# A change to a kernel

A Trainium2 kernel in raw Bass. Each change is traced through the code before it is run; then its result is given, and at the end why.

## The inputs

From the reference program:

~~~python
D_MODEL = 1024
BATCH = 1
SEQ = 1024
DEPTH = 1
CTX_LEN = 256
GRID_W = 64
GLA_HEADS = 4
GLA_DK = 128
GLA_DV = 256
GLA_KW = GLA_HEADS * GLA_DK
GLA_VW = GLA_HEADS * GLA_DV
GATE_RANK = 16
GATE_NORM = 16.0
CHUNK = 64
ROPE_BASE = 10000.0
POOL_WINDOWS = (2, 4, 8, 16)
POOL_GROUPS = 4
POOL_W = D_MODEL
POOL_GW = POOL_W // POOL_GROUPS
EPS = 1e-6
IN_SPLITS = (GLA_KW, GLA_KW, GLA_VW, GLA_VW, GATE_RANK, GATE_RANK, POOL_W, POOL_W, D_MODEL, D_MODEL)
D_IN = 2 * GLA_KW + 2 * GLA_VW + 2 * GATE_RANK + 2 * POOL_W + 2 * D_MODEL
HEAD_DIM = 64
ATT_W = D_MODEL // 2
NA_HEADS = ATT_W // HEAD_DIM
NA_ROWS_MAX = 8
NA_COLS = 16
NA_QCOLS = 16
SG_W = D_MODEL // 4
SG_GROUPS = 4
SG_CHUNK = 128
CV_W = D_MODEL // 4
CV_GROUPS = 4
CV_KERNEL = 31
MIX_W = ATT_W + SG_W + CV_W
N_IN = 3 * ATT_W + 2 * SG_W + 2 * CV_W
D_FF = 256 * ((8 * D_MODEL // 3 + 255) // 256)
FFN_KERNEL = 3
NEG_INF = -1e30
_drawn_inputs = setup_inputs
def setup_inputs(seed=0):
    out = dict(first_inputs(seed))
    for name, value in second_inputs(seed + 1).items():
        if name != "x":
            out[name + "_2"] = value
    return out
def setup_inputs(seed=0):
    import zlib
    import numpy as np
    out = dict(_drawn_inputs(seed))
    spreads = {}
    factors = {'b_mod': 4.782,
     'ctx_2': 3.207,
     'norm1_g_2': 5.269,
     'na_rpb_2': 7.679,
     'sg_norm_g_2': 8.0,
     'sg_norm_b_2': 23.446,
     'sg_b_2': 4.878,
     'cv_b_2': 64.0,
     'cv_norm_g_2': 57.01,
     'cv_norm_b_2': 177.796,
     'norm2_g_2': 3.541,
     'ffn_conv_b_2': 23.086}
    for name, (base, spread) in spreads.items():
        noise = np.random.default_rng([zlib.crc32(name.encode()), seed]).standard_normal(out[name].shape)
        drawn = base * np.exp(spread * noise) if base else spread * noise
        out[name] = __import__('jax').numpy.asarray(drawn.astype(out[name].dtype))
    for name, factor in factors.items():
        out[name] = (out[name] * factor).astype(out[name].dtype)
    return out
~~~

## The kernel

This version passes the check below. Parts that the changes do not touch are left out, as marked.

~~~python
from contextlib import ExitStack
import concourse.bass as bass
from concourse import mybir
F32 = mybir.dt.float32
F32R = mybir.dt.float32r
I32 = mybir.dt.int32
ACT = mybir.ActivationFunctionType
ALU = mybir.AluOpType
P = 128
D = 1024
KT = D // P
T = 1024
C = 256
TA = T + C
H = 512
EPS = 1e-6
HEADS, DK, DV = 4, 128, 256
CH = 128
NC = TA // CH
NCX = T // CH
# ... lines 21 to 26 left out
GROUPS = FT // 2
TAPS = 31
# ... lines 29 to 42 left out
    count, first = 0, []
# ... lines 44 to 61 left out
_COLS = [("norm_g", 8), ("b_mod", 24), ("gla_g", 2), ("pool_scale", 8), ("final_g", 8),
         ("ada_b", 48), ("norm1_g", 8), ("norm2_g", 8), ("sg_g", 2), ("sg_b", 2), ("cv_w", 2 * TAPS),
         ("cv_b", 2), ("cv_g", 2), ("cv_nb", 2), ("ff_w", 3 * FT), ("ff_b", FT), ("final_g2", 8)]
COL = {}
_at = 0
for _name, _n in _COLS:
    COL[_name] = _at
    _at += _n
NCOL = _at
def build(nc, modt, modw, cond, crow, cols, mats, tabs, hmask, inv, sgb, xT, ctxT, ctx2T, wall, wup, sgw, bias,
          out):
    ctx = ExitStack()
    with ctx:
# ... lines 75 to 83 left out
            n = (n + 31) // 32 * 32
            assert offset % 32 == 0 and offset + n <= nc.sbuf_usable_end, (name, offset + n)
            return nc.alloc_sbuf_tensor_at(name, shape, dt, offset=offset), offset + n
# ... lines 87 to 95 stand in the diff
        gain = keep("gain", [P, 2, KT])
        shift = keep("shift", [P, 2, KT])
        scale_b = keep("scale_b", [P, KT])
        cc = keep("cc", [P, KT, 2])
        mat = keep("mat", [P, 4, P])
        mod_sum = keep("mod_sum", [P, 2, 4])
        one = keep("one", [P, 1])
        tick = keep("tick", [P, 1])
        epsc = keep("epsc", [P, 1])
        eps2 = keep("eps2", [P, 1])
        both_gain = keep("both_gain", [P, KT])
# ... lines 107 to 112 stand in the diff
        g = ctx.enter_context(nc.psum_tensor("g", [P, 6, H], F32))
        proj_d = dram("proj_d", [T_POOL, P, TA])
        w_in = [sem("w_in0"), sem("w_in1")]
# ... lines 116 to 156 left out
        pt_d = dram("pt_d", [NCX, P, H])
        qi_d = dram("qi_d", [NCX, P, 1024])
# ... lines 159 to 292 left out
        KB = 1024
# ... lines 294 to 303 left out
        zcs, a = at("zcs", [P, 8, T], z_at)
        hpad, a = at("hpad", [P, 2, T + TAPS - 1], a)
        vsq, b = at("vsq", [P, NCX, C], a)
        vtok, c_ = at("vtok", [P, NCX, 256], b)
        sgw_sb, c_ = at("sgw_sb", [P, 4, P], c_)
        sgb_sb, _ = at("sgb_sb", [P, 2, P], c_)
# ... lines 310 to 319 left out
        heads_out = [at("ao0", [P, T], c_)[0], at("ao1", [P, T], z_at + 8 * KB)[0]]
# ... lines 321 to 327 left out
        kept_in, _ = at("kept_in", [P, 4, T], arena + 32 * KB)
        heads_in, _ = at("heads_in", [P, 3, T], arena + 96 * KB)
# ... lines 330 to 344 left out
        z_cv = sem("z_cv")
# ... lines 346 to 348 left out
        y_pe = sem("y_pe")
        y_act = sem("y_act")
        y_dve = sem("y_dve")
        sg_in = sem("sg_in")
# ... lines 353 to 371 left out
        at_ao = sem("at_ao")
# ... lines 373 to 405 left out
        def pe_tile(pe, t0, i=None, tiles=0, units=0, xhi=None, xlo=None, ready=(), between=None, begin=0):
# ... lines 407 to 409 left out
            for n in range(UNIT[t0 + 1] - u0):
# ... lines 411 to 413 left out
                first, last = pe_unit(pe, b, xhi, xlo, tokens, range(KT), range(0, 1024, P), bank,
# ... lines 415 to 417 left out
                last.then_inc(unit_done, 1)
# ... lines 419 to 483 left out
        def view(x, first, *dims):
            return bass.AP(x.tensor, x.offset + first, [x.ap[0]] + [list(d) for d in dims])
# ... lines 486 to 495 left out
        CHUNKS = [NCX, NCX + 1] + list(range(NCX))
# ... lines 497 to 506 left out
        def _(sp):
# ... lines 508 to 512 left out
            def first_weight(t):
                sp.dma_start(w_raw[:, t, :], wall[t]).then_inc(w_in[t], 16)
            mod_pair(0)
            sp.dma_start(col[:, :], cols).then_inc(const_in, 16)
# ... lines 517 to 530 left out
            def weights(first, last):
                with sp.Fori(first, last) as i:
                    for b in range(2):
                        sp.wait_ge(w_split, i * 2 + (b - 1))
                        sp.dma_start(w_raw[:, b, :], wall2[i, b]).then_inc(w_in[b], 16)
            def weight(t):
                sp.wait_ge(w_split, t - 1)
                sp.dma_start(w_raw[:, t % 2, :], wall[t]).then_inc(w_in[t % 2], 16)
            def p_load(p):
                c, b, more = CHUNKS[p], p % 2, CHUNKS[p] < NCX
                if p >= 2:
                    sp.wait_ge(p_kt, p - 1)
                    sp.wait_ge(p_vtr, p)
                    if CHUNKS[p - 1] < NCX:
# ... lines 545 to 618 left out
            for c in range(NCX):
                u_store(8 + c)
                if c + F_BUFS < NCX:
# ... lines 622 to 627 left out
            weights(T_POOL // 2 + 1, (T_PAIR + 5) // 2)
            weight(T_PAIR + 5)
            bias6 = bias.rearrange("r c (i j) q k -> r c i j q k", j=2)
# ... lines 631 to 637 stand in the diff
                i, k = s // 16, s % 16
                if s + 4 < STEPS:
                    sp.wait_ge(at_sc, s + 1)
# ... lines 641 to 645 left out
                if s == 44:
# ... lines 647 to 650 left out
                    sp.dma_start(kept_in[:, :, :], cs_d.rearrange("t p n -> p t n")).then_inc(kept_back, 16)
# ... lines 652 to 656 left out
                if s == 50:
                    sp.wait_ge(at_sp, 12)
                    sp.wait_ge(kept_out, 144)
                    sp.dma_start(heads_in[:, :, :], ao_d.rearrange("t p n -> p t n")).then_inc(kept_back, 16)
            weights((T_W2 + 7) // 2, NT // 2)
            sp.wait_ge(w_split, NT - 2)
            sp.dma_start(w_raw[:, 0, :], wall[NT - 1]).then_inc(w_in[0], 16)
# ... lines 664 to 680 left out
        def _(pool):
            def split(b, high, raw):
                pool.wait_ge(w_in[b], raw)
                nc.gpsimd.tensor_tensor(w_hi[:, b, :], w_raw[:, b, :], one[:, 0:1].to_broadcast([P, 1024]),
                                        ALU.mult).then_inc(w_high, 1)
                pool.wait_ge(w_high, high + 1)
                nc.gpsimd.tensor_tensor(w_lo[:, b, :], w_raw[:, b, :], w_hi[:, b, :],
# ... lines 688 to 693 left out
            def split_pairs(first, last):
                with pool.Fori(first, last) as i:
# ... lines 696 to 698 left out
            with pool.Fori(1, HALVES) as i:
                for b in range(2):
                    pool.wait_ge(w_high, i * 2 + (b + 2))
                    nc.gpsimd.tensor_tensor(w_lo[:, b, :], w_raw[:, b, :], w_hi[:, b, :],
# ... lines 703 to 766 left out
        def _(act):
# ... lines 768 to 800 left out
            def mod_rows(p):
# ... lines 802 to 804 left out
                act.activation(mod_row[:, p % 2, :], g[0:2, 4 + p % 2, 0:2 * P], ACT.Copy).then_inc(cond_ready, 1)
            def weight_high(t):
                act.wait_ge(w_in[t % 2], 16 * (t // 2) + 16)
                act.wait_ge(w_begun, t)
                act.activation(w_hi[:, t % 2, :], w_raw[:, t % 2, :], ACT.Copy).then_inc(w_high, 1)
# ... lines 810 to 849 left out
            act.activation(start_root, g[:, 2, 0:C], ACT.Sqrt, bias=epsc[:, 0:1]).then_inc(std_ready, 1)
# ... lines 851 to 856 left out
            def load_weight(t):
                act.wait_ge(w_split, t - 1)
                act.dma_start(w_raw[:, t % 2, :], wall[t]).then_inc(w_in[t % 2], 16)
# ... lines 860 to 883 left out
            def f_kept(c, l):
                b, m = c % 2, 1 << l
                act.wait_ge(f_rec, REC * c + 2 if l == 0 else rec(c, l - 1, 4))
                act.activation(inner(lq[:, l + 1], m), inner(bq[:, :, :], m), ACT.Copy).then_inc(f_cpy, 1)
                if l == 0:
                    act.activation(outer(bk[:, :, :], m), outer(kc[:, b], m), ACT.Copy)
                    act.activation(inner(lk[:, l], m), inner(kc[:, b], m), ACT.Copy).then_inc(f_cpy, 1)
                else:
                    act.wait_ge(f_rec, rec(c, l - 1, 5))
                    act.activation(inner(lk[:, l], m), inner(bk[:, :, :], m), ACT.Copy).then_inc(f_cpy, 1)
# ... lines 894 to 897 left out
            def p_last(p):
# ... lines 899 to 909 left out
                act.dma_start(kt_d[c].rearrange("p (a n) -> p a n", n=C), kt_at(b)).then_inc(p_out[b], 16)
            def p_chunk(p):
# ... lines 912 to 940 left out
                if more:
# ... lines 942 to 946 left out
                    for d in range(2):
                        act.activation(qi[:, d, :, 64 * d:64 * d + 64], bq[:, :, 64 * d:64 * d + 64],
                                       ACT.Copy).then_inc(f_cpy, 1)
# ... lines 950 to 999 left out
            def q_high(grp):
# ... lines 1001 to 1003 left out
                for n in (2 * grp, 2 * grp + 1):
                    act.activation(dh[:, grp % 2, n % 2, :], qd[:, n, :], ACT.Copy).then_inc(q_dh, 1)
# ... lines 1006 to 1037 left out
            def o_head(h, root, squares_too):
# ... lines 1039 to 1044 left out
                for v in range(2):
                    act.wait_ge(o_n, h * 2 + (v + 2))
                    act.activation(ah[:, h * 2 + v, :], oall[:, h * 2 + v, :], ACT.Copy).then_inc(o_h, 1)
# ... lines 1048 to 1068 left out
            def a_high(i, b, load):
                act.wait_ge(a_m, i * 2 + (b + 3))
                act.activation(bh[:, i * 2 + b, :], mix[:, i * 2 + b, :], ACT.Copy).then_inc(a_mh, 1)
# ... lines 1072 to 1130 left out
            def pair_k_high(n, part, src):
                tok = unit_tokens(part)
                for j in range(2):
                    act.activation(packed_k[n % 2][j][head_rows(j), tok], src[head_rows(j), 0:tok.stop - tok.start],
                                   ACT.Copy, scale=0.125).then_inc(at_hi, 1)
            def pair_q_high(n, part, src):
                for j in range(2):
                    act.activation(by_row(packed_q[n % 2][j][head_rows(j), :], part),
                                   by_block(src[head_rows(j), :]), ACT.Copy).then_inc(at_hi, 1)
            def pair_values(n, part, src, free):
                tok = unit_tokens(part)
                act.activation(values[n % 2][:, tok], src[:, 0:tok.stop - tok.start], ACT.Copy).then_inc(free, 1)
# ... lines 1143 to 1156 left out
            def branch_half(n, v):
                t, u = CV_ORDER[v], UNIT[T_CV] + 4 * n + v
                act.wait_ge(unit_done, u + 1)
                act.activation(zcs[:, t, half_of(n)], pb[u % 2][:, :],
                               ACT.Copy if t < 2 else ACT.Sigmoid if t < 4 else ACT.Gelu_apprx_tanh)\
# ... lines 1162 to 1171 left out
            act.dma_start(sgw_sb[:, :, :], sgw).then_inc(sg_in, 16)
            act.dma_start(sgb_sb[:, :, :], sgb).then_inc(sg_in, 16)
# ... lines 1174 to 1179 left out
            act.activation(ctx_root[:, :], g[:, 2, 0:C], ACT.Sqrt, bias=epsc[:, 0:1]).then_inc(std_ready, 1)
            for t in range(4):
                read_out(T_SG + t, zcs[:, 4 + t, :], ACT.Gelu_apprx_tanh)
# ... lines 1183 to 1185 left out
                        act.activation(xh[:, k, T:TA], ctx_raw[:, k, :], ACT.Identity,
                                       bias=modc[:, 24 + k:25 + k]).then_inc(xh_ready, 1)
            def pair_unit(u):
# ... lines 1189 to 1215 stand in the diff
            v.then_inc(y_act, 1)
            pair_values(0, 2, pair_unit(u_v + 2), bank_free[u_v % 2])
            for n in range(2):
                pair_q_high(0, n, pair_unit(u_q + n))
            queries_across(0)
            act.wait_ge(z_dve, 1)
# ... lines 1222 to 1230 stand in the diff
                           ACT.Sqrt, bias=epsc[:, 0:1]).then_inc(z_act, 1)
            def at_exp(s):
                b = s % 2
                act.wait_ge(at_nm, s + 1)
                act.activation(pr[:, b, 0:HL], pr[:, b, 0:HL], ACT.Exp, bias=tiny[:, b, 2:3],
                               accum_out=tiny[:, b, 3:4])
                act.activation(pr[:, b, HL:HL + C], pb[b][:, 0:C], ACT.Exp,
                               bias=tiny[:, b, 2:3], accum_out=tiny[:, b, 4:5]).then_inc(at_ex, 1)
            def at_heads(s):
# ... lines 1240 to 1243 left out
                act.activation(at_tokens(br, bc)(heads_out[i % 2][:, :]),
                               g[:, 4, P:2 * P].rearrange("p (r c) -> p r c", c=16), ACT.Copy)\
                   .then_inc(at_ao, 1)
                if s % 16 == 15 and i < 3:
                    act.wait_ge(at_ao, s // 2 + 1)
                    act.wait_ge(kept_out, 96 + 16 * i)
                    act.dma_start(ao_d[i], heads_out[i % 2][:, :]).then_inc(kept_out, 16)
            def at_beside(s):
# ... lines 1252 to 1256 left out
                if kind == "K":
                    pair_k_high(n, part, g[:, 5, :])
# ... lines 1259 to 1266 left out
            def conv_silu(t):
                act.wait_ge(z_dve, 6 + t)
                n, m = COL["cv_g"] + t, COL["cv_nb"] + t
                act.activation(zcs[:, t, :], zcs[:, t, :], ACT.Silu, scale=col[:, n:n + 1],
                               bias=col[:, m:m + 1]).then_inc(z_act, 1)
            def operand_high(dst, src):
                act.activation(mh[:, dst, :], src, ACT.Copy).then_inc(y_act, 1)
# ... lines 1274 to 1277 left out
            for s in range(STEPS):
# ... lines 1279 to 1282 left out
                act.activation(ptr[:, s % 2, :],
                               g[:, 2:4, :].rearrange("p a n -> p (a n)")[:, 0:HL + C], ACT.Copy)\
# ... lines 1285 to 1296 left out
                if s == 7:
                    act.wait_ge(z_act, 4)
                    act.dma_start(cs_d[2:4].rearrange("t p n -> p t n"), zcs[:, 0:2, :]).then_inc(kept_out, 16)
                if s == 45:
                    act.wait_ge(kept_back, 128)
                for j in KEPT_AT[s - 45] if 45 <= s < 48 else ():
                    operand_high(4 + j, kept_in[:, j, :])
                if 52 <= s < 55:
                    if s == 52:
                        act.wait_ge(kept_back, 144)
                    operand_high(s - 52, heads_in[:, s - 52, :])
            at_heads(STEPS - 1)
            act.wait_ge(at_ao, STEPS // 2)
            operand_high(3, heads_out[1][:, :])
# ... lines 1311 to 1327 left out
            def first_copy(v, dst):
                u = U_FF + v
                act.wait_ge(unit_done, u + 1)
                act.activation(dst, pb[u % 2][:, :], ACT.Copy).then_inc(bank_free[u % 2], 1)
# ... lines 1332 to 1353 left out
            def f_copy(t0, kt, tile, i=None):
                for n in range(2):
# ... lines 1356 to 1359 left out
                    act.activation(gp[:, kt, 1 + H * n:1 + H * n + H], pb[u % 2][:, :], ACT.Copy)\
                       .then_inc(bank_free[u % 2], 1)
            def f_silu(kt, tile, i=None):
                fb = COL["ff_b"] + tile
# ... lines 1364 to 1366 left out
                bias_of = col[:, fb:fb + 1] if i is None else col[:, bass.ds(i * 4 + fb, 1)]
                act.activation(sgm[:, kt, :], cb[:, kt, :], ACT.Silu, bias=bias_of).then_inc(f_sil, 1)
            def f_high(par, kt, tile, i=None):
# ... lines 1370 to 1372 left out
                act.activation(hh[:, par, kt, :], cb[:, kt, :], ACT.Copy).then_inc(f_hh, 1)
# ... lines 1374 to 1422 left out
        def _(dve):
            def mod_tile(kept, buf, landed, tile, row, ctx_done=None):
# ... lines 1425 to 1427 left out
                if ctx_done is not None:
                    nc.vector.tensor_tensor_reduce(
                        out=prod[:, :], in0=raw, in1=crow_sb[:, row + 1, :], scale=1.0,
                        scalar=0.0, op0=ALU.mult, op1=ALU.add,
                        accum_out=mod_sum[:, 1, kept:kept + 1]).then_inc(mod_ctx, 1)
                    dve.wait_ge(mod_ctx, ctx_done)
                nc.vector.tensor_tensor_reduce(
                    out=prod[:, :], in0=raw, in1=crow_sb[:, row, :], scale=1.0,
                    scalar=0.0, op0=ALU.mult, op1=ALU.add,
                    accum_out=mod_sum[:, 0, kept:kept + 1]).then_inc(mod_free, 1)
# ... lines 1438 to 1466 left out
            def start_mods(k):
# ... lines 1468 to 1471 left out
                nc.vector.tensor_scalar(gain[:, :, k], pb[k % 2][:, 2:4], scale_b[:, k:k + 1],
                                        col[:, ng:ng + 1], ALU.add, ALU.mult).then_inc(gain_ready, 1)
# ... lines 1474 to 1496 left out
            nc.vector.tensor_scalar(scale_b[:, :], col[:, bs:bs + 8], 1.0, None, ALU.add).then_inc(gain_ready, 1)
# ... lines 1498 to 1607 left out
            def p_chunk(p):
# ... lines 1609 to 1625 left out
                for d in range(2):
                    dve.wait_ge(p_av, 2 * p + 2)
                    step_, last = (-1, H + HEADS - 1) if d == 0 else (1, 0)
# ... lines 1629 to 1677 left out
            def q_gate(grp):
# ... lines 1679 to 1684 left out
                for u in range(4 * grp, 4 * grp + 4):
# ... lines 1686 to 1691 left out
                    nc.vector.scalar_tensor_tensor(
                        yb[:, u % 2, :], pb[unit % 2][:, :], col[:, scale + n:scale + n + 1],
# ... lines 1694 to 1704 left out
            with dve.Fori(0, HEADS) as h:
# ... lines 1706 to 1715 left out
                def norm_and_gate(v):
                    t, gg = h * 2 + v, COL["gla_g"] + v
# ... lines 1718 to 1721 left out
                    nc.vector.scalar_tensor_tensor(oall[:, t, :], oall[:, t, :], col[:, gg:gg + 1],
# ... lines 1723 to 1759 left out
            gb = COL["b_mod"] + 16
            nc.vector.tensor_tensor(modx[:, 16:24], modx[:, 16:24], col[:, gb:gb + 8], ALU.add)\
              .then_inc(gain_ready, 1)
            dve.wait_ge(mod_kept, 15)
            ab, fg = COL["ada_b"], COL["final_g"]
            gains(1, 24, col[:, ab:ab + 16], col[:, COL["norm1_g"]:COL["norm1_g"] + 8], 19)
            nc.vector.tensor_tensor(modx[:, 40:72], modx[:, 40:72], col[:, ab + 16:ab + 48], ALU.add)
            nc.vector.tensor_tensor(both_root[:, :], col[:, fg:fg + 8], col[:, fg:fg + 8], ALU.mult)\
              .then_inc(gain_ready, 1)
            dve.wait_ge(gain_ready, 24)
            nc.vector.tensor_tensor(both_gain[:, :], gain[:, 0, :], col[:, fg:fg + 8], ALU.mult)\
# ... lines 1771 to 1821 left out
            out_low(1, KT - 1)
            dve.wait_ge(sq_ready, SQ2)
            nc.vector.tensor_reduce(ctx_sum[:, :], ctx_sq[:, :, :].rearrange("p k n -> p n k"),
# ... lines 1825 to 1830 stand in the diff
            nc.vector.reciprocal(ctx_root[:, :], ctx_root[:, :]).then_inc(rstd_ready, 1)
            dve.wait_ge(rstd_ready, 6)
# ... lines 1833 to 1861 left out
            for t in range(2):
                v = nc.vector.tensor_tensor(hpad[:, t, half:half + T], zcs[:, t, :], zcs[:, 2 + t, :], ALU.mult)
# ... lines 1864 to 1904 stand in the diff
                                    ALU.subtract).then_inc(z_dve, 1)
            pair_k_low(1, 0, pb[u_k1 % 2], bank_free[u_k1 % 2])
            def at_stage(n):
# ... lines 1908 to 1914 left out
                        evicted(dve, PAIR_UNITS[2])
                nc.vector.tensor_copy(vs2[:, n % 2, :].rearrange("p (r c) -> p r c", c=32),
# ... lines 1917 to 1923 stand in the diff
                    zcs[:, 6 + t, :].rearrange("p (n q) -> p n q", q=CH),
# ... lines 1925 to 1931 stand in the diff
            def at_values(index, n, i):
                dve.wait_ge(at_vt, index + 1)
                if n is None:
                    if i >= 2:
                        dve.wait_ge(at_pv, 16 * (i - 1))
                    nc.vector.tensor_copy(vcx[:, i % 2, :], g[:, 5, 0:C]).then_inc(at_vtk, 1)
# ... lines 1938 to 1941 left out
            def at_scores(s):
# ... lines 1943 to 1949 left out
                nc.vector.tensor_tensor_reduce(
                    out=pr[:, b, 0:HL], in0=g[:, b, 0:HL], in1=at_bias[:, s % 4, :], scale=1.0, scalar=-3e38,
                    op0=ALU.add, op1=ALU.max, accum_out=tiny[:, b, 0:1]).then_inc(at_sc, 1)
                nc.vector.tensor_reduce(tiny[:, b, 1:2], pb[b][:, 0:C], mybir.AxisListType.X,
# ... lines 1954 to 1958 left out
            def at_beside(s):
# ... lines 1960 to 1963 left out
                if kind == "W":
# ... lines 1965 to 1968 left out
                    nc.vector.scalar_tensor_tensor(
                        x2[:, m, half], x2[:, m, half], col[:, COL["final_g"] + m:COL["final_g"] + m + 1],
# ... lines 1971 to 1979 left out
            def conv_power(q):
                if q == 0:
                    dve.wait_ge(z_act, 2)
                at_q = zcs[:, 2 + q // 2, H * (q % 2):H * (q % 2) + H]
                nc.vector.reciprocal(at_q, at_q).then_inc(z_dve, 1)
            def conv_scaled(t):
                dve.wait_ge(z_dve, 2 * t + 3)
                nc.vector.tensor_tensor(zcs[:, t, :], zcs[:, t, :], zcs[:, 2 + t, :], ALU.mult).then_inc(z_dve, 1)
            def operand_low(dst, src, count):
                dve.wait_ge(y_act, count)
                nc.vector.tensor_tensor(ml[:, dst, :], src, mh[:, dst, :], ALU.subtract).then_inc(y_dve, 1)
# ... lines 1991 to 1994 left out
            for s in range(STEPS):
# ... lines 1996 to 2013 left out
                if s in (45, 46):
                    dve.wait_ge(kept_back, 128)
# ... lines 2016 to 2031 stand in the diff
              .then_inc(gain_ready, 1)
            nc.vector.memset(gp[:, :, 0:1], 0.0)
# ... lines 2034 to 2086 left out
            def f_taps(units, kt, tile, i=None):
                fw = COL["ff_w"] + 3 * tile
# ... lines 2089 to 2092 left out
                for tap in range(3):
                    w = col[:, fw + tap:fw + tap + 1] if i is None else col[:, bass.ds(i * 12 + (fw + tap), 1)]
                    if tap == 0:
                        v = nc.vector.tensor_scalar(cb[:, kt, :], gp[:, kt, 0:T], w, None, ALU.mult)
                    else:
                        v = nc.vector.scalar_tensor_tensor(cb[:, kt, :], gp[:, kt, tap:tap + T], w,
                                                           cb[:, kt, :], ALU.mult, ALU.add)
                    v.then_inc(f_cv, 1)
                    if tap < 2:
                        dve.wait_ge(f_cv, step(3 * tile + tap + 1, i, 12))
# ... lines 2103 to 2174 left out
            def fin_normalised(n, m):
                half, gain_at = slice(H * n, H * n + H), COL["final_g2"] + m
# ... lines 2177 to 2196 left out
        def _(pe):
            for b in range(2):
                pe.sem_inc(bank_free[b], 1)
            def pe_half(t0, n, operands, ready=None):
# ... lines 2201 to 2203 left out
                first, last = pe_unit(pe, t0 % 2, operands[0], operands[1], half_of(n), range(KT),
                                      range(0, 1024, P), u % 2, ready)
                first.then_inc(w_begun, 1)
                last.then_inc(unit_done, 1)
# ... lines 2208 to 2236 left out
            for t in range(HALVES):
# ... lines 2238 to 2240 left out
                if t == 6:
                    pe.wait_ge(sq_used, US1)
                    pe.matmul(g[:, 2, 0:C], mean_d, start_sum, start=True, stop=True).then_inc(o_st, 1)
# ... lines 2244 to 2302 left out
            def p_keys(p):
# ... lines 2304 to 2308 left out
                for d in range(2):
                    for h in range(HEADS):
                        mm = pe.transpose(g[:, 4 + d, CH * h:CH * h + CH], kd[:, d, h, :], ident)
                mm.then_inc(p_ktr, 1)
            for p in range(NC):
                t0, more = T_ZA + 3 * p, CHUNKS[p] < NCX
# ... lines 2315 to 2342 left out
            for c in range(NCX):
# ... lines 2344 to 2367 left out
            for grp in range(4):
# ... lines 2369 to 2372 left out
                for m in range(2):
                    for half in range(2):
                        u = UNIT[T_POOL] + 4 * grp + 2 * m + half
                        pe.wait_ge(bank_free[u % 2], u // 2 + 1)
                        first, last = pe_unit(pe, t % 2, dh[:, grp % 2], dl[:, grp % 2],
# ... lines 2378 to 2381 left out
                        last.then_inc(unit_done, 1)
            def o_means(h):
                pe.wait_ge(o_sq, h + 1)
                pe.wait_ge(o_std, h + 1)
                for u in range(2):
                    for v in range(2):
                        mm = pe.matmul(g[:, u, :], mean_v, osq[:, v, H * u:H * u + H], start=(v == 0),
# ... lines 2389 to 2414 left out
            for n in range(2):
                for v in range(4):
                    pe_half(T_CV + 4 * n + v, n, (xh, xl), KT * (n + 3) + 1)
                    if n == 0 and v == 0:
                        out_means(1)
# ... lines 2420 to 2425 stand in the diff
                for t in range(2):
                    for n in range(2):
# ... lines 2428 to 2456 stand in the diff
                        mm = pe.matmul(g[r:r + 64, 2 * t + n // 4, CH * (n % 4):CH * (n % 4) + CH],
                                       vtok[:, n, 64 * q:64 * q + 64], sgw_sb[:, q, :], start=True, stop=True)
# ... lines 2459 to 2465 stand in the diff
                    pe.wait_ge(d_free, units_before(s))
                if index:
# ... lines 2468 to 2470 left out
                for c in range(2 if n is None else 4):
                    v = values[i % 2][:, T + P * c:T + P * c + P] if n is None else vs2[:, n % 2, P * c:P * c + P]
                    mm = pe.transpose(g[:, 5, P * c:P * c + P], v, ident)
                mm.then_inc(at_vt, 1)
            def at_scores(s):
# ... lines 2476 to 2489 left out
                pe.matmul(pb[s % 2][:, 0:C], q[:, block:block + P], keys[:, T:TA], start=True, stop=False)
                pe.matmul(g[:, s % 2, 0:HL], low, local(keys[rows, :]), start=False, stop=True)
                pe.matmul(pb[s % 2][:, 0:C], low, keys[rows, T:TA], start=False, stop=True).then_inc(at_s, 1)
            def at_output(s):
# ... lines 2494 to 2496 left out
                pe.transpose(g[:, 4, P:2 * P], osb[:, s // 2 % 2, :], ident).then_inc(at_ot, 1)
            def half_unit(dst, t0, tokens, operands, kts, first_col, begun, ended, last_ready=None):
                n = tokens.stop - tokens.start
                xhi, xlo = operands
                for k in kts:
                    if last_ready is not None and k == kts[-1]:
                        pe.wait_ge(y_dve, last_ready)
                    at_k = first_col + P * (k - kts[0])
                    for w, x in ((w_hi, xhi), (w_lo, xhi), (w_hi, xlo)):
                        mm = pe.matmul(dst[:, 0:n], w[:, t0 % 2, at_k:at_k + P], x[:, k, tokens],
                                       start=(begun and k == kts[0] and w is w_hi and x is xhi),
                                       stop=(ended and k == kts[-1] and x is xlo))
                        if k == kts[0] and w is w_hi and x is xhi:
                            first = mm
                return first, mm
            def at_beside(s):
# ... lines 2513 to 2518 left out
                        pe.wait_ge(d_free, d)
                    pe.wait_ge(at_vtk, values_seen(s))
# ... lines 2521 to 2527 stand in the diff
                                            range(4, 8), H * (part // 2 % 2), True, True)
                    if part % 4 == 0:
                        first.then_inc(w_begun, 1)
                    last.then_inc(d_done, 1)
                else:
# ... lines 2533 to 2536 left out
                    first, last = half_unit(g[:, 5, :], t0, unit_tokens(part), (xh, xl),
# ... lines 2538 to 2540 left out
                    if second:
                        last.then_inc(d_done, 1)
# ... lines 2543 to 2548 left out
            for s in range(STEPS):
# ... lines 2550 to 2554 left out
                for c in range(5):
                    mm = pe.transpose(g[:, 2 + c // 4, P * (c % 4):P * (c % 4) + P], pr[:, s % 2, P * c:P * c + P],
                                      ident)
# ... lines 2558 to 2572 left out
                for c in range(5):
                    n = P * (c + br) if c < 3 else P * (c - 3)
                    v = (vtk[:, bc % 2] if c < 3 else vcx[:, i % 2])[:, n + 64 * j:n + 64 * j + 64]
                    mm = pe.matmul(g[:, 4, 64 * j:64 * j + 64], ptr[:, s % 2, P * c:P * c + P], v,
# ... lines 2577 to 2583 stand in the diff
            for n in range(2):
                for p in range(4):
                    t0 = T_W2 + 4 + 4 * n + p
                    pe.wait_ge(w_split, t0 + 1)
                    for j in range(2):
                        u = UNIT[T_W2] + KT * n + 2 * p + j
                        pe.wait_ge(bank_free[u % 2], u // 2 + 1)
                        first, last = half_unit(pb[u % 2], t0, half_of(n), (mh, ml), range(4), H * j, True, True,
                                                13 if n == 0 and p == 0 and j == 0 else None)
                        if j == 0:
                            first.then_inc(w_begun, 1)
                        last.then_inc(unit_done, 1)
                    if n == 1 and p == 0:
                        res_mean(0)
            def f_up(group, i=None):
                for n in range(4):
                    pe_tile(pe, UP[group] + n, i, 12, 2 * F_UNITS, mh, ml)
            def f_down(group, i=None):
                pe.wait_ge(f_hl, step(2 * group + 2, i, 4))
                for h in range(2):
                    t0 = DOWN[group] + h
                    pe.wait_ge(w_split, step(t0 + 1, i, 12))
                    for m in range(4):
                        for n in range(2):
                            u = UNIT[t0] + 2 * m + n
                            pe.wait_ge(bank_free[u % 2], step(u // 2 + 1, i, F_UNITS))
                            first, last = pe_unit(pe, t0 % 2, hh[:, group % 2], hl[:, group % 2],
# ... lines 2611 to 2614 left out
                            last.then_inc(unit_done, 1)
# ... lines 2616 to 2636 left out
            last = GROUPS - 1
            for n in range(2):
                for m in range(KT):
                    t0, u = DOWN[last] + m // 4, DOWN_LAST + KT * n + m
# ... lines 2641 to 2643 left out
                    begun, ended = pe_unit(pe, t0 % 2, hh[:, last % 2], hl[:, last % 2],
# ... lines 2645 to 2652 left out
def arrays_of(inputs):
# ... lines 2654 to 2672 left out
    first = [up[0:1], up[1:2], up[FT:FT + 1], up[FT + 1:FT + 2]]
# ... lines 2674 to 2690 left out
    cw = f["cv_w_2"][0].reshape(TAPS, 2, P).transpose(2, 1, 0).reshape(P, 2 * TAPS)
    fw = f["ffn_conv_w_2"][0].reshape(3, FT, P).transpose(2, 1, 0).reshape(P, 3 * FT)
    vecs = {"norm_g": f["norm_g"], "b_mod": f["b_mod"], "gla_g": f["gla_norm_g"],
            "pool_scale": f["pool_scale"], "final_g": f["final_norm_g"], "ada_b": f["ada_b_2"],
            "norm1_g": f["norm1_g_2"], "norm2_g": f["norm2_g_2"], "sg_g": f["sg_norm_g_2"],
            "sg_b": f["sg_norm_b_2"], "cv_b": f["cv_b_2"], "cv_g": f["cv_norm_g_2"],
            "cv_nb": f["cv_norm_b_2"], "ff_b": f["ffn_conv_b_2"], "final_g2": f["final_norm_g_2"]}
    cols = np.concatenate([{"cv_w": cw, "ff_w": fw}[n] if n in ("cv_w", "ff_w") else columns(vecs[n])
# ... lines 2699 to 2727 left out
    for n, wdw in enumerate(WINDOWS):
# ... lines 2729 to 2770 left out
~~~

## The check

Each version is built for the chip and then run in the instruction-level simulator with its race detector on. The run must end, and the outputs must be finite and agree with the reference within bounds. A version can fail by a data race, a semaphore race, a deadlock, NaN or inf, wrong values, a read of memory that it has not written, or a refusal by the build. The simulator fills memory that was never written with NaN and refuses most reads of bytes that still belong to an earlier tile.

## Change 1, to the kernel above

~~~diff
--- before.py
+++ after.py
@@ -87,9 +87,6 @@
         def keep(name, shape, dt=F32):
             t, place["next"] = at(name, shape, place["next"], dt)
             return t
-        w_raw = keep("w_raw", [P, 2, 1024])
-        w_hi = keep("w_hi", [P, 2, 1024], F32R)
-        w_lo = keep("w_lo", [P, 2, 1024], F32R)
         col = keep("col", [P, NCOL])
         modx = keep("modx", [P, 72])
         modc = keep("modc", [P, 72])
@@ -107,6 +104,9 @@
         both_root = keep("both_root", [P, KT])
         dec = keep("dec", [P, NC, 8])
         vstat = keep("vstat", [P, 4, NCX])
+        w_raw = keep("w_raw", [P, 2, 1024])
+        w_hi = keep("w_hi", [P, 2, 1024], F32R)
+        w_lo = keep("w_lo", [P, 2, 1024], F32R)
         ident, mean_d, mean_v, mean_g = (mat[:, n, :] for n in range(4))
         arena = place["next"]
         pb = [ctx.enter_context(nc.psum_tensor(f"pb{i}", [P, H], F32)) for i in range(2)]
@@ -631,7 +631,7 @@
             def bias_load(s):
                 bc, br, j = step_of(s)
                 sp.dma_start(at_bias[:, s % 4, :], bias6[br, bc, s // 16, j]).then_inc(bias_in[s % 4], 16)
-            sp.wait_ge(y_act, 2)
+            sp.wait_ge(y_act, 3)
             for s in range(4):
                 bias_load(s)
             for s in range(STEPS):
@@ -1189,27 +1189,29 @@
                 act.wait_ge(unit_done, u + 1)
                 return pb[u % 2]
             u_k, u_v, u_q, u_k1, _ = PAIR_UNITS
-            act.wait_ge(y_pe, 2)
-            for n in range(NCX):
-                v = act.activation(vtok[:, n, :], g[:, n // 2, C * (n % 2):C * (n % 2) + C], ACT.Copy,
-                                   accum_out=vstat[:, 0, n:n + 1])
-            v.then_inc(y_act, 1)
-            pair_k_high(0, 0, pair_unit(u_k))
-            act.wait_ge(y_dve, 1)
+            def gating_tokens(first):
+                act.wait_ge(y_pe, 2 + first // 4)
+                for n in range(4):
+                    v = act.activation(vtok[:, first + n, :], g[:, 4 + n // 2, C * (n % 2):C * (n % 2) + C], ACT.Copy,
+                                       accum_out=vstat[:, 0, first + n:first + n + 1])
+                v.then_inc(y_act, 1)
+            gating_tokens(0)
+            for n in range(3):
+                pair_k_high(0, n, pair_unit(u_k + n))
+            gating_tokens(4)
+            act.wait_ge(y_dve, 2)
             act.wait_ge(xl_ready, 6 * KT)
             for n in range(NCX):
                 v = act.activation(vsq[:, n, :], vtok[:, n, :], ACT.Square, bias=vstat[:, 0, n:n + 1],
                                    accum_out=vstat[:, 1, n:n + 1])
             v.then_inc(y_act, 1)
-            act.wait_ge(y_act, 2)
+            act.wait_ge(y_act, 3)
             act.activation(vstat[:, 1, :], vstat[:, 1, :], ACT.Sqrt, scale=1.0 / C,
                            bias=epsc[:, 0:1]).then_inc(y_act, 1)
-            for n in (1, 2):
-                pair_k_high(0, n, pair_unit(u_k + n))
             pair_values(0, 0, pair_unit(u_v), bank_free[u_v % 2])
             keys_across(0)
             pair_values(0, 1, pair_unit(u_v + 1), bank_free[(u_v + 1) % 2])
-            act.wait_ge(y_dve, 3)
+            act.wait_ge(y_dve, 4)
             for n in range(NCX):
                 v = act.activation(vtok[:, n, :], vtok[:, n, :], ACT.Identity, scale=vstat[:, 1, n:n + 1],
                                    bias=vstat[:, 2, n:n + 1])
@@ -1222,9 +1224,9 @@
             act.activation(zcs[:, 2:4, :], zcs[:, 0:2, :], ACT.Square).then_inc(z_act, 1)
             for n in range(2):
                 if n == 0:
-                    act.wait_ge(y_pe, 3)
+                    act.wait_ge(y_pe, 4)
                 pair_k_high(1, n, pair_unit(u_k1 + n))
-            act.wait_ge(y_dve, 5)
+            act.wait_ge(y_dve, 6)
             act.dma_start(cs_d[0:2].rearrange("t p n -> p t n"), zcs[:, 6:8, :]).then_inc(kept_out, 16)
             act.wait_ge(z_pe, 2)
             act.activation(zcs[:, 2:4, :].rearrange("p t (u n) -> p (t u) n", u=2), g[:, 0:4, :],
@@ -1825,6 +1827,7 @@
                                     mybir.AxisListType.X, ALU.add).then_inc(sq_used, 1)
             dve.wait_ge(kept_out, 64)
             half = TAPS // 2
+            nc.vector.tensor_scalar(vstat[:, 3, 0:2], col[:, COL["sg_b"]:COL["sg_b"] + 2], float(C), None, ALU.mult)
             nc.vector.memset(hpad[:, :, 0:half], 0.0).then_inc(pads, 1)
             nc.vector.memset(hpad[:, :, half + T:half + T + half], 0.0).then_inc(pads, 1)
             dve.wait_ge(std_ready, 8)
@@ -1864,41 +1867,48 @@
             v.then_inc(pads, 1)
             dve.wait_ge(pads, 3)
             cw, cbias = COL["cv_w"], COL["cv_b"]
+            def conv_sum(t):
+                return g[:, 2 * t:2 * t + 2, :].rearrange("p a n -> p (a n)")
             for t in range(2):
-                nc.vector.tensor_scalar(zcs[:, t, :], hpad[:, t, 0:T], col[:, cw + TAPS * t:cw + TAPS * t + 1],
+                nc.vector.tensor_scalar(conv_sum(t), hpad[:, t, 0:T], col[:, cw + TAPS * t:cw + TAPS * t + 1],
                                         col[:, cbias + t:cbias + t + 1], ALU.mult, ALU.add).then_inc(z_cv, 1)
             def taps(first, last):
                 with dve.Fori(first, last) as tap:
                     for t in range(2):
                         dve.wait_ge(z_cv, tap * 2 + (t - 1))
                         nc.vector.scalar_tensor_tensor(
-                            zcs[:, t, :], hpad[:, t, bass.ds(tap, T)],
+                            conv_sum(t), hpad[:, t, bass.ds(tap, T)],
                             col[:, bass.ds(tap + (cw + TAPS * t), 1)],
-                            zcs[:, t, :], ALU.mult, ALU.add).then_inc(z_cv, 1)
+                            conv_sum(t), ALU.mult, ALU.add).then_inc(z_cv, 1)
             u_k, u_v, u_q, u_k1, _ = PAIR_UNITS
             taps(1, 5)
             for k in range(KT):
                 ctx_low(k)
-            taps(5, 14)
-            nc.vector.tensor_scalar(vstat[:, 3, 0:2], col[:, COL["sg_b"]:COL["sg_b"] + 2], float(C), None, ALU.mult)
-            dve.wait_ge(y_act, 1)
-            nc.vector.tensor_scalar(vstat[:, 0, :], vstat[:, 0, :], -1.0 / C, None, ALU.mult).then_inc(y_dve, 1)
-            dve.wait_ge(y_dve, 1)
             dve.wait_ge(y_pe, 1)
             for t in range(2):
-                nc.vector.scalar_tensor_tensor(sgb_sb[:, t, :], g[:, 4, P * t:P * t + P], vstat[:, 3, t:t + 1],
-                                               sgb_sb[:, t, :], ALU.mult, ALU.add)
-            for n, (first, last) in enumerate(((14, 17), (17, 18), (18, 20))):
+                v = nc.vector.scalar_tensor_tensor(sgb_sb[:, t, :], g[:, 4, P * t:P * t + P], vstat[:, 3, t:t + 1],
+                                                   sgb_sb[:, t, :], ALU.mult, ALU.add)
+            v.then_inc(y_dve, 1)
+            taps(5, 14)
+            for n, (first, last) in enumerate(((14, 17), (17, 18), (18, 19))):
                 pair_k_low(0, n, pb[(u_k + n) % 2], bank_free[(u_k + n) % 2])
                 taps(first, last)
-            dve.wait_ge(y_act, 3)
+            dve.wait_ge(y_act, 2)
+            nc.vector.tensor_scalar(vstat[:, 0, :], vstat[:, 0, :], -1.0 / C, None, ALU.mult).then_inc(y_dve, 1)
+            taps(19, 21)
+            dve.wait_ge(y_act, 4)
             nc.vector.reciprocal(vstat[:, 1, :], vstat[:, 1, :]).then_inc(y_dve, 1)
-            dve.wait_ge(y_dve, 2)
+            dve.wait_ge(y_dve, 3)
             nc.vector.tensor_tensor(vstat[:, 2, :], vstat[:, 0, :], vstat[:, 1, :], ALU.mult).then_inc(y_dve, 1)
-            for n, (first, last) in enumerate(((20, 23), (23, 25))):
+            for n, (first, last) in enumerate(((21, 24), (24, 26))):
                 taps(first, last)
                 pair_q_low(0, n, pb[(u_q + n) % 2], bank_free[(u_q + n) % 2])
-            taps(25, TAPS)
+            taps(26, TAPS - 1)
+            for t in range(2):
+                dve.wait_ge(z_cv, 2 * TAPS - 3 + t)
+                nc.vector.scalar_tensor_tensor(
+                    zcs[:, t, :], hpad[:, t, TAPS - 1:TAPS - 1 + T], col[:, cw + TAPS * t + TAPS - 1:cw + TAPS * t + TAPS],
+                    conv_sum(t), ALU.mult, ALU.add).then_inc(z_cv, 1)
             dve.wait_ge(z_pe, 1)
             nc.vector.tensor_tensor(zcs[:, 0:2, :].rearrange("p t (u n) -> p (t u) n", u=2),
                                     zcs[:, 0:2, :].rearrange("p t (u n) -> p (t u) n", u=2), g[:, 0:4, :],
@@ -1917,7 +1927,7 @@
                                       values[i % 2][:, 0:T].rearrange("p (r c) -> p r c", c=GRID_W)
                                       [:, :, first:first + 32]).then_inc(at_sp, 1)
             at_stage(0)
-            dve.wait_ge(y_pe, 3)
+            dve.wait_ge(y_pe, 4)
             for t in range(2):
                 n = COL["sg_g"] + t
                 v = nc.vector.scalar_tensor_tensor(
@@ -1925,7 +1935,7 @@
                     g[:, 2 * t:2 * t + 2, :].rearrange("p a (n q) -> p (a n) q", q=CH), col[:, n:n + 1],
                     sgb_sb[:, t, :].unsqueeze(1).to_broadcast([P, NCX, CH]), ALU.mult, ALU.add)
             v.then_inc(y_dve, 1)
-            dve.wait_ge(y_dve, 4)
+            dve.wait_ge(y_dve, 5)
             nc.vector.tensor_tensor(zcs[:, 6:8, :], zcs[:, 6:8, :], zcs[:, 4:6, :], ALU.mult)\
               .then_inc(y_dve, 1)
             pair_k_low(1, 1, pb[(u_k1 + 1) % 2], bank_free[(u_k1 + 1) % 2])
@@ -2016,16 +2026,16 @@
                     part = r1[:, half_of(s - 45)]
                     nc.vector.reciprocal(part, part).then_inc(rstd_ready, 1)
                 for j in KEPT_AT[s - 45] if 45 <= s < 48 else ():
-                    operand_low(4 + j, kept_in[:, j, :], 5 + j)
+                    operand_low(4 + j, kept_in[:, j, :], 6 + j)
                 if 52 <= s < 55:
-                    operand_low(s - 52, heads_in[:, s - 52, :], s - 43)
+                    operand_low(s - 52, heads_in[:, s - 52, :], s - 42)
                 dve.wait_ge(at_pv, s + 1)
                 dve.wait_ge(at_r, s + 1)
                 if s >= 4:
                     dve.wait_ge(at_ot, s // 2 - 1)
                 nc.vector.tensor_scalar(osb[:, s // 2 % 2, 64 * b:64 * b + 64], g[:, 4, 64 * b:64 * b + 64],
                                         tiny[:, b, 6:7], None, ALU.mult).then_inc(at_o, 1)
-            operand_low(3, heads_out[1][:, :], 12)
+            operand_low(3, heads_out[1][:, :], 13)
             gains_x = COL["norm2_g"]
             nc.vector.scalar_tensor_tensor(gain[:, 0, :], modx[:, 56:64], 1.0,
                                            col[:, gains_x:gains_x + 8], ALU.add, ALU.mult)\
@@ -2420,6 +2430,12 @@
                     if n == 1 and v == 3:
                         pe.wait_ge(sq_used, US2)
                         pe.matmul(g[:, 2, 0:C], mean_d, ctx_sum[:, :], start=True, stop=True).then_inc(o_st, 1)
+            pe.wait_ge(sg_in, 32)
+            for q in range(4):
+                t, r = q // 2, 64 * (q % 2)
+                mm = pe.matmul(g[r:r + 64, 4, P * t:P * t + P], mean_v[:, 0:64], sgw_sb[:, q, :], start=True,
+                               stop=True)
+            mm.then_inc(y_pe, 1)
             for t in range(4):
                 pe_tile(pe, T_SG + t)
             def conv_means(src):
@@ -2428,29 +2444,28 @@
                         mm = pe.matmul(g[:, 2 * t + n, :], mean_g, src[:, t, H * n:H * n + H], start=True,
                                        stop=True)
                 mm.then_inc(z_pe, 1)
+            def gating_transposes(first):
+                for n in range(4):
+                    for t in range(2):
+                        o = CH * (first + n)
+                        mm = pe.transpose(g[:, 4 + n // 2, C * (n % 2) + P * t:C * (n % 2) + P * t + P],
+                                          zcs[:, 6 + t, o:o + CH], ident)
+                mm.then_inc(y_pe, 1)
             evicted(pe, UNIT[T_PAIR])
-            pe.wait_ge(sg_in, 32)
-            for q in range(4):
-                t, r = q // 2, 64 * (q % 2)
-                mm = pe.matmul(g[r:r + 64, 4, P * t:P * t + P], mean_v[:, 0:64], sgw_sb[:, q, :], start=True,
-                               stop=True)
-            mm.then_inc(y_pe, 1)
-            for n in range(NCX):
-                for t in range(2):
-                    o = (2 * n + t) * P
-                    mm = pe.transpose(g[:, o // H, o % H:o % H + P], zcs[:, 6 + t, CH * n:CH * n + CH], ident)
-            mm.then_inc(y_pe, 1)
+            pe.wait_ge(y_dve, 1)
+            gating_transposes(0)
             pe.wait_ge(xl_ready, 6 * KT)
             pe.wait_ge(xh_ready, 6 * KT)
             pe_tile(pe, T_PAIR)
+            pe.wait_ge(y_act, 1)
+            gating_transposes(4)
             pe_tile(pe, T_PAIR + 1)
             pe_tile(pe, T_PAIR + 2)
             pe.wait_ge(z_cv, 2 * TAPS)
-            pe.wait_ge(y_act, 1)
             conv_means(zcs[:, 0:2, :])
             def gating_products():
                 pe.wait_ge(z_dve, 1)
-                pe.wait_ge(y_act, 4)
+                pe.wait_ge(y_act, 5)
                 for n in range(NCX):
                     for q in range(4):
                         t, r = q // 2, 64 * (q % 2)
@@ -2459,7 +2474,7 @@
                 mm.then_inc(y_pe, 1)
             pe_tile(pe, T_PAIR + 3, between=gating_products)
             pe.wait_ge(z_act, 1)
-            pe.wait_ge(y_dve, 4)
+            pe.wait_ge(y_dve, 5)
             conv_means(zcs[:, 2:4, :])
             def at_transposed(s, index, n, i):
                 if s is not None:
@@ -2521,7 +2536,7 @@
                 if kind == "W":
                     t0 = T_W2 + part // 4
                     if part == 0:
-                        pe.wait_ge(y_dve, 9)
+                        pe.wait_ge(y_dve, 10)
                     if part % 4 == 0:
                         pe.wait_ge(w_split, t0 + 1)
                     first, last = half_unit(g[:, 5, :], t0, slice(H * (part % 2), H * (part % 2) + H), (mh, ml),
@@ -2577,7 +2592,7 @@
                                    start=(c == 0), stop=(c == 4))
                 mm.then_inc(at_pv, 1)
             at_output(STEPS - 1)
-            pe.wait_ge(y_dve, 12)
+            pe.wait_ge(y_dve, 13)
             def res_mean(n):
                 pe.wait_ge(sq_used, US2 + 7 * n + 7)
                 pe.matmul(g[:, n, :], mean_d, f_spare[:, n, :], start=True, stop=True).then_inc(o_st, 1)
~~~

### Trace

1. Hunks in diff order.
   - `w_raw`, `w_hi`, `w_lo` move behind `vstat` in the `keep` list.
   - SP bias load: wait `y_act` 2 becomes 3.
   - ACT: `gating_tokens(0)` and `(4)` replace the eight-copy loop and read banks 4 and 5 of `g`. The three `pair_k_high(0, n)` sit between them. The waits become `y_dve` 2 and 4 and `y_act` 3.
   - ACT: `y_pe` 3 becomes 4, `y_dve` 5 becomes 6.
   - DVE: the `vstat[:, 3, 0:2]` product moves up.
   - DVE: the convolution accumulates in `conv_sum(t)`, banks 0 to 3, with a peeled last tap. The `sgb_sb` update now increments `y_dve`.
   - DVE: `y_pe` 3 becomes 4, `y_dve` 4 becomes 5.
   - DVE `operand_low` counts: 6+j, s-42, 13.
   - PE: `sgw` means move before T_SG, and the transposes split into two groups of four.
   - PE: waits `y_act` 5, `y_dve` 5, 10 and 13.

2. Space. Each kept tensor is rounded up to 32 bytes, so reordering leaves `arena` at the same byte. `w_raw` to `w_lo` take 8 KiB each per partition in either order. No overlap and no growth.

3. `y_pe` sequence: `sgw` means 1, transposes 0-3 give 2, transposes 4-7 give 3, `gating_products` 4. ACT waits `2 + first // 4`, which is 2 then 3. DVE waits 1 for `sgb_sb` and 4 for the products, and ACT waits 4. All agree.

4. Do banks 4 and 5 survive reuse? The `sgw` means occupy bank 4, columns 0 to 255. DVE reads them and raises `y_dve` to 1, and PE waits `y_dve` 1 before `gating_transposes(0)`. Group 0 writes banks 4 and 5 at `4 + n // 2`, n from 0 to 3, columns 0 to 511. ACT copies them and sets `y_act` 1, and PE waits `y_act` 1 before `gating_transposes(4)`. The second group writes tokens 4 to 7 and ACT reads after `y_pe` 3. Closed by these waits. The users of bank 4 before the moved `sgw` means are partly in left-out lines and stay undecided.

5. `conv_sum`: t=0 is banks 0-1, t=1 banks 2-3, 1024 fp32 each, matching T. The write is fp32 from VectorE, and each tap reads one PSUM tensor plus `hpad` in SBUF. The Trainium skill's PSUM page allows at most one PSUM tensor input on VectorE, so the operand is legal. The earlier reader of bank 2 is the ACT `ctx_root` square root, which increments `std_ready`; DVE has waited `std_ready` 8 before the first `conv_sum`. PE no longer puts the gating transposes in banks 0-3.

6. Tap counts. Initial pair: `z_cv` 1 and 2. Tap 1, t=0 waits 1 and t=1 waits 2. Tap 15, t=0 waits 29, and its predecessor (tap 14, t=0) is increment 29. The ranges 1-5, 5-14, 14-17, 17-18, 18-19, 19-21, 21-24, 24-26, 26-30 cover taps 1 to 29, ending at 60. The peeled tap waits 59+t; tap 29, t=0 is increment 59. The last pair reaches 62 = `2 * TAPS`, which PE awaits before `conv_means` overwrites banks 0-3. Closed.

7. Is there a cycle? PE issues `sgw` means, T_SG, transposes 0, T_PAIR, then waits `y_act` 1, which ACT gives before any `pair_k_high`. DVE's `sgb_sb` needs only `y_pe` 1. DVE reaches `y_act` 2 after three `pair_k_low`; ACT has the matching `pair_k_high` calls before `gating_tokens(4)`. ACT's `y_dve` 2 follows. No cycle appears in the printed lines.

8. `y_act` sequence: tokens 1 and 2, squares 3, root 4, Identity 5, then `operand_high` 6 to 13. ACT waits 3 before the root; DVE waits 2 before scaling `vstat[:, 0]` and 4 before the reciprocal; PE waits 5 for the products. SP's 3 covers the squares. `operand_low` uses 6+j (6 to 9), s-42 (10, 11, 12 for s=52 to 54) and 13. All agree.

9. `y_dve` sequence: `sgb_sb` 1, `vstat[:, 0]` 2, reciprocal 3, product 4, gated value 5, product with `zcs` 6. ACT's waits 2, 4, 6 and DVE's 3 and 5 agree. Then the eight `operand_low` calls: four kept tiles give 7 to 10, three heads give 11 to 13, and `operand_low(3, heads_out[1][:, :], 13)` gives 14.

10. PE users of that sequence. Part 0 of "W" waits 10: tiles 4 to 7 are ready, correct. After the last `at_output`, `pe.wait_ge(y_dve, 13)` means `ml` 0 to 2 are ready, correct. Next is `half_unit(pb[u % 2], t0, half_of(n), (mh, ml), range(4), H * j, True, True, 13 if n == 0 and p == 0 and j == 0 else None)`, an unchanged line. Inside, `if last_ready is not None and k == kts[-1]: pe.wait_ge(y_dve, last_ready)` stands before the k=3 matmuls.

11. Does that 13 still cover `ml[:, 3, :]`? Before the change the total was 5+8 = 13, so 13 named the last `operand_low`. Now the total is 14, and 13 was already met by the wait just above. PE therefore reads `mh[:, 3, tokens]` and `ml[:, 3, tokens]` with no wait on increment 14, nor on `operand_high(3)`, which is `y_act` 13.

12. Might another wait order it? `w_split` concerns weights. `bank_free[u % 2]` for the first unit counts evictions of earlier units, which do not follow `operand_low(3)`. Later calls pass `None`. `at_output(STEPS - 1)` depends on `osb`, which DVE writes before `operand_low(3)`, and on ACT not at all for `mh` 3. PE has about nine matmuls for k=0 to 2 ahead, while ACT must still evict `at_heads(STEPS - 1)`, then copy 1024 columns, and DVE subtract them. Nothing orders the accesses.

13. Forecast: the renumbering is consistent except for the unchanged `last_ready` of 13. The unordered read of `ml[:, 3, :]` and `mh[:, 3, :]` by PE against DVE's and ACT's writes exists on every schedule, and the race detector should report it. Wrong sums would follow from it only afterwards. The undecided point in step 4 ranks below it.

Verdict before the run: it fails with a data race (chance of passing: 4 in 100).

### Result

The version failed with a data race.

~~~text
RaceCondition: Single-core race (core 0)
WRITE(mh_147) without proper synchronization with prior op READ(mh_147) which is PE instruction #7583, but this WRITE is only synchronized with PE instructions through #7572.
Prior Instruction I-16232 :  PE Matmult out=[dt.float32@pb1_set:[[512, 128], [1, 512]]] in=[dt.float32r@mh_147_set+3072:[[8192, 128], [1, 512]], dt.float32r@w_lo_68_set+1408:[[2048, 128], [1, 128]]] start_tensor_calc=False stop_tensor_calc=False tile_size=(128, 128) tile_position=(0, 0) 
Current Instruction I-3575 : ACT Activation wait:S[at_ao]>=32 out=[dt.float32r@mh_147_set+3072:[[8192, 128], [1, 1024]]] in=[dt.float32@ao1_175_set:[[1024, 128], [1, 1024]], 0, 1, 0] func=ActivationFunctionType.Copy  update:S[y_act]++1
~~~

## Why change 1 failed

Another version passed the same check. Against the failing version:

~~~diff
--- before.py
+++ after.py
@@ -2604,7 +2604,7 @@
                         u = UNIT[T_W2] + KT * n + 2 * p + j
                         pe.wait_ge(bank_free[u % 2], u // 2 + 1)
                         first, last = half_unit(pb[u % 2], t0, half_of(n), (mh, ml), range(4), H * j, True, True,
-                                                13 if n == 0 and p == 0 and j == 0 else None)
+                                                14 if n == 0 and p == 0 and j == 0 else None)
                         if j == 0:
                             first.then_inc(w_begun, 1)
                         last.then_inc(unit_done, 1)
~~~

The fault is a wait count left unrenumbered. In the failing version `y_dve` gains one early increment, on the `sgb_sb` update. The last `operand_low(3, heads_out[1][:, :], 13)` therefore raises it to 14, where it was 13 in the passing kernel. The `half_unit` call still passes `13`, which `pe.wait_ge(y_dve, 13)` before `res_mean` has already met. In the first unit the PE then reaches k=3 with nothing ordering it behind `operand_high(3, ...)` or its `operand_low`.

The message fits. `mh`+3072 is tile 3. `w_lo`+1408 is 1024 + 3·128, which means buffer 1 and j=0. Tokens start at 0, so n=0. With three matmuls per k, the `w_lo` matmul of k=3 is the eleventh, and 7583 − 7572 = 11, so this is likely the p=0 unit. The ACT write waits only `at_ao` 32.

The change from 13 to 14 cures it: increment 14 follows `operand_low`, which waits `y_act` 13, the ACT copy. Both `mh` and `ml` are covered. In the passing kernel 13 named that same last increment.

The rule comes from the code and the Trainium skill's architecture overview: engines synchronise only through semaphores. On a chip the PE could read old bytes of tile 3, so a chip run is exposed too (not run).

The trace in hindsight. The forecast was right. Steps 9 to 11 decided it: `y_dve` ends at 14 while `last_ready` stays 13, already met. Recounted: 6 increments up to the product, 4 kept tiles to 10, 3 heads to 13, the last 14; `z_cv` ends at 62. Step 13 named both `ml` and `mh`; the message reports the `mh` pair of PE read and ACT write. Step 12 rested partly on left-out `bank_free` and eviction lines. Step 4's doubt about earlier users of bank 4 is settled for the simulator by the passing version, which keeps that move; the chip is not run.

To carry over. When a change adds an increment early on a counted semaphore, list every later wait on it, including counts passed as function arguments such as `last_ready`, and check that each still names the same producer.
